# A change to a kernel

A Trainium2 kernel in raw Bass. Each change is traced through the code before it is run; then its result is given, and at the end why.

## The inputs

From the reference program:

~~~python
D_MODEL = 1024
BATCH = 1
SEQ = 1024
DEPTH = 2
DEC_BATCH = 8
DEC_SEQ = 8
PAST_LEN = 2048
PAGE_SIZE = 128
N_A = DEPTH // 2
N_B = DEPTH - N_A
D_RNN = D_MODEL
N_LRU_BLOCKS = 4
LRU_BW = D_RNN // N_LRU_BLOCKS
CONV_W = 4
C_GATE = 8.0
N_HEADS = 16
N_KV_HEADS = 4
HEAD_DIM = 64
GROUP = N_HEADS // N_KV_HEADS
WINDOW = 128
ATTN_BLOCK = WINDOW
N_BUCKETS = 32
MAX_DISTANCE = 128
D_FF = 3 * D_MODEL
FFN_CONV_W = 3
EPS = 1e-6
NEG_INF = -1e30
kernel_name = "yoco_rglru_swa_sink_convffn_step"
~~~

The reference program's inputs, by name, type and shape:

~~~text
x_prompt: float32 [1, 1024, 1024]
x_sample: float32 [8, 8, 1024]
state_lru_h: float32 [1, 8, 1024]
state_lru_conv: float32 [1, 8, 3, 1024]
state_ffn_conv: float32 [2, 8, 2, 3072]
cache_k_win: float32 [8, 128, 4, 64]
cache_v_win: float32 [8, 128, 4, 64]
a_norm: float32 [1, 1024]
a_w_in: float32 [1, 1024, 2048]
a_conv_w: float32 [1, 4, 1024]
a_conv_b: float32 [1, 1024]
a_gate_r_w: float32 [1, 4, 256, 256]
a_gate_r_b: float32 [1, 1024]
a_gate_i_w: float32 [1, 4, 256, 256]
a_gate_i_b: float32 [1, 1024]
a_lambda: float32 [1, 1024]
a_w_out: float32 [1, 1024, 1024]
kv_norm: float32 [1024]
w_kv: float32 [1024, 512]
b_kv: float32 [512]
k_norm: float32 [64]
b_norm: float32 [1, 1024]
w_q: float32 [1, 1024, 1024]
b_q: float32 [1, 1024]
q_norm: float32 [1, 64]
sinks: float32 [1, 16]
w_o: float32 [1, 1024, 1024]
b_o: float32 [1, 1024]
rel_bias: float32 [32, 16]
f_norm: float32 [2, 1024]
f_w_up: float32 [2, 1024, 6144]
f_conv_w: float32 [2, 3, 3072]
f_conv_b: float32 [2, 3072]
f_w_down: float32 [2, 3072, 1024]
~~~

## The kernel

This version passes the check below. Parts that the changes do not touch are left out, as marked.

~~~python
from contextlib import ExitStack
import numpy as np
import concourse.bass as bass
from concourse import mybir
P = 128
F32 = mybir.dt.float32
F32R = mybir.dt.float32r
ACT = mybir.ActivationFunctionType
ALU = mybir.AluOpType
AX_X = mybir.AxisListType.X
ds = bass.ds
D = 1024
SEQ = 1024
DEC_B = 8
DEC_T = 8
NS = DEC_B * DEC_T
T = SEQ + NS
KD = D // P
# ... lines 19 to 23 left out
HEADS = 16
KV_HEADS = 4
HD = 64
WIN = 128
NB = SEQ // WIN
LS = WIN + DEC_T
BUCKETS = 32
# ... lines 31 to 33 left out
SCALE = HD ** -0.5
CHUNKS = [(0, 384), (384, 384), (768, 320)]
FB = 6
NFB = FT // FB
FV = 384
# ... lines 39 to 42 left out
N_Q = N_KV + 2
N_O = N_Q + KD // 2
N_F1 = N_O + KD // 2
N_END = N_F1 + NFB * (FB + KD // 2)
(C_ANORM, C_CONVW, C_CONVB, C_RB, C_IB, C_LAM, C_KVN, C_BN, C_FN, C_BO, C_BQ, C_BKV, C_SCONV, C_SH) = \
# ... lines 48 to 54 stand in the diff
class Tally:
    def __init__(self, eng, sem):
        self.eng, self.sem, self.at = eng, sem, 0
    def mark(self, ins):
        ins.then_inc(self.sem, 1)
        self.at = self.at + 1
    def settle(self):
        self.eng.wait_ge(self.sem, self.at)
# ... lines 63 to 65 left out
def build(nc, A):
    with ExitStack() as ctx:
        def sem(name):
            return ctx.enter_context(nc.semaphore(name))
        base = (nc.sbuf_base + 63) // 64 * 64
        top = [base]
        def at(name, shape, dt, offset):
            return nc.alloc_sbuf_tensor_at(name, shape, dt, offset=offset)
        def take(name, shape, dt):
            offset = top[0]
            top[0] += (int(np.prod(shape[1:])) * 4 + 31) // 32 * 32
            return at(name, shape, dt, offset)
# ... lines 78 to 81 left out
        reg_h = top[0]
# ... lines 83 to 89 left out
        rstd = take("rstd", [P, T], F32)
        t1 = take("t1", [P, T], F32)
        t2 = take("t2", [P, T], F32)
        pcol = take("pcol", [P, KD, NPROW + 4], F32)
# ... lines 94 to 96 left out
        ident = take("ident", [P, P], F32)
        ones = take("ones", [P, P], F32)
        blockones = take("blockones", [P, P], F32)
        epst = take("epst", [P, 1], F32)
        qkn = take("qkn", [P, 2], F32)
        sp = take("sp", [P, 2, KD], F32)
        spt = take("spt", [P, 4, KD], F32)
# ... lines 104 to 110 stand in the diff
        xclo = at("xclo", [P, 2, T], F32R, reg_h + (KD + 2) * T * 4)
        xrows = at("xrows", [P, 9, D], F32, reg_h)
# ... lines 113 to 132 stand in the diff
        fout = at("fout", [18, D_FF], F32, reg_h)
        lout = at("lout", [LROW, D], F32, reg_h + D_FF * 4)
        ps = ctx.enter_context(nc.psum_tensor("ps", [P, 8, 512], F32))
# ... lines 136 to 138 left out
        bank_ready = [sem(f"bank_ready{b}") for b in range(6)]
        bank_free = [sem(f"bank_free{b}") for b in range(6)]
# ... lines 141 to 188 left out
        ck_in = sem("ck_in")
        cv_in = sem("cv_in")
        bias_in = [sem(f"bias_in{g}") for g in range(KV_HEADS)]
        sbias_in = sem("sbias_in")
        sink_in = sem("sink_in")
        prep_dve = sem("prep_dve")
        vnew_in = sem("vnew_in")
        hsq = sem("hsq")
        hmean = sem("hmean")
        hroot = sem("hroot")
        hnorm = sem("hnorm")
        prep_tr = sem("prep_tr")
        prep_cp = sem("prep_cp")
        qs_ready = sem("qs_ready")
        sc_ready = sem("sc_ready")
        sc_read = sem("sc_read")
        max_ready = sem("max_ready")
        exp_done = sem("exp_done")
# ... lines 207 to 220 stand in the diff
            return ps[:, b, 0:CHUNKS[c][1]]
        def sp_view(buf, hist):
            w = SEQ + hist
            return buf[:, 0:w], buf[:, w:w + DEC_B * (DEC_T + hist)].rearrange("p (b t) -> p b t", b=DEC_B)
        def gate_tiles(c, m):
            if m == 0:
                return t1[:, :], t2[:, :]
# ... lines 228 to 233 stand in the diff
            return w.rearrange("(k p) n -> p k n", p=P)[:, :, ds(col, P)]
        setup = [("x", tt, half) for tt in range(3) for half in range(2)]
        setup += [("x", tt, half) for tt in range(3, 6) for half in range(2)]
# ... lines 237 to 239 left out
        SET_BANK = [0, 1, 2, 3, 4, 5] + [0, 1, 2, 3, 4, 5] + [0, 1] + [2, 1, 4, 5, 2, 1] + [6, 7]
# ... lines 241 to 275 left out
        def end_out(m):
            tt, h = ends[m]
            w = P if tt < 8 else NS
# ... lines 279 to 284 stand in the diff
            if layer == 0:
                for m in range(2):
                    b = 6 + len(jobs) % 2
                    outs = [(ps[0:LROW, b, i * P:(i + 1) * P], lstash[:, 4 * m + i, :]) for i in range(4)]
                    jobs.append((outs, ps[0:LROW, b, :], lout[:, m * 512:(m + 1) * 512]))
            for m in range(FT // 4):
                b = 6 + len(jobs) % 2
                outs = [(ps[0:18, b, i * P:(i + 1) * P], fstash[:, 4 * m + i, :]) for i in range(4)]
                jobs.append((outs, ps[0:18, b, :], fout[:, m * 512:(m + 1) * 512]))
            return jobs
        def prep_jobs():
            jobs = []
            for m in range(4):
                outs = []
                for q in range(4):
                    blk, a = 2 * m + q // 2, q % 2
# ... lines 301 to 309 stand in the diff
                outs = []
                for q in range(4):
# ... lines 312 to 318 stand in the diff
            def token_rows(tt):
                if tt < 8:
                    src, dst = A["x_prompt"][0, tt * P:(tt + 1) * P, :], xrows[:, tt, :]
                else:
                    src, dst = A["x_sample"].rearrange("b t d -> (b t) d"), xrows[0:NS, 8, :]
                eng.dma_start(dst, src).then_inc(rows_in[tt], 16)
            def parameter_rows():
                rows = [(0, A["a_norm"]), (1, A["a_conv_w"][0]), (5, A["a_conv_b"]), (6, A["a_gate_r_b"]),
# ... lines 327 to 329 left out
                count = 0
                for r, src in rows:
                    eng.dma_start(prow[r:r + src.shape[0], :], src).then_inc(prm_in, 16)
                    count += 1
                bq = A["b_q"].rearrange("o (a e j d) -> o a e j d", a=2, e=2, j=4)
                for e in range(2):
                    for a in range(2):
                        dst = prow[14:15, a * 512:a * 512 + 512].rearrange("o (j e d) -> o j e d", j=4, e=2)[:, :, e, :]
                        eng.dma_start(dst, bq[:, a, e, :, :]).then_inc(prm_in, 16)
# ... lines 339 to 414 left out
            for t in range(KD):
                a, j, n, s = t // 4, t % 4, N_Q + t // 2, t % 2
                eng.wait_ge(lo_ready[s], n)
                for e in range(2):
                    dst = raw[s][:, :].rearrange("p (k e d) -> p k e d", k=KD, e=2)[:, :, e, :]
                    eng.dma_start(dst, wq[:, :, a, e, j, :]).then_inc(raw_ready[s], 16)
            def attention_data():
# ... lines 422 to 439 stand in the diff
                    eng.dma_start(vnew[:, r, :], kvrow[r * DEC_T:(r + 1) * DEC_T, 2, :]).then_inc(vnew_in, 16)
                for i, name in enumerate("kv"):
                    out = A[f"{name}_win_s"].rearrange("r w h d -> r w (h d)")
                    old = A[f"cache_{name}_win"].rearrange("r w h d -> r w (h d)")
                    eng.dma_start(out[:, 0:WIN - DEC_T, :], old[:, DEC_T:, :]).then_inc(win_out, 16)
# ... lines 445 to 448 left out
                eng.dma_start(A["v_win_p"][0].rearrange("w h d -> w (h d)"), vt[:, NB - 1, :]).then_inc(win_out, 16)
# ... lines 450 to 482 left out
        def _(pe):
# ... lines 484 to 714 left out
            jobs = prep_jobs()
            def prep_job(m):
                for o, i in jobs[m][0]:
                    last = pe.transpose(o, i, ident[0:i.shape[0], 0:i.shape[0]])
                last.then_inc(prep_tr, 1)
            for m in range(3):
                pe.wait_ge(bank_free[m], N_O)
                prep_job(m)
            head_stats(2 + KD - 2)
            for m in range(3, 6):
                pe.wait_ge(bank_free[m], N_O)
                if m == 4:
                    pe.wait_ge(hnorm, 2)
# ... lines 728 to 764 stand in the diff
                            pe.matmul(ps[o0:o0 + 32, 2 * e, c0:c0 + WIN], q, kct[h0:h0 + HD, a, r * WIN:(r + 1) * WIN],
                                      start=True, stop=True)
                            last[e] = pe.matmul(ps[o0:o0 + 32, 2 * e, c0 + WIN:c0 + LS], q, kf[h0:h0 + HD, a, new],
                                                start=True, stop=True)
                for e in range(2):
                    last[e].then_inc(sc_ready, 1)
# ... lines 771 to 828 stand in the diff
                for s in range(2):
                    unit(N_O + i, s, KD, nhi, nlo)
# ... lines 831 to 836 left out
            for b in range(6):
                pe.wait_ge(bank_free[b], N_END)
# ... lines 839 to 848 left out
        def _(act):
# ... lines 850 to 1025 left out
            def state_copy(layer, m):
                _, view, dst = state_jobs(layer)[m]
                act.wait_ge(fst_tr, STATE0[layer] + m + 1)
                act.activation(dst, view, ACT.Copy).then_inc(fst_cp, 1)
            def states_to_dram(layer):
# ... lines 1031 to 1034 left out
                if layer == 0:
                    for dst, lo, hi in ((A["lru_conv_p"][0, 0], 32, 35),
                                        (A["lru_conv_s"][0].rearrange("b w d -> (b w) d"), 0, 24),
                                        (A["lru_h_p"][0], 35, 36), (A["lru_h_s"][0], 24, 32)):
                        act.dma_start(dst, lout[lo:hi, :]).then_inc(states_out, 16)
            ffn(0, N_F0, 2, "")
            norm_hi(2, 2, [1, 2])
            def head_roots(i):
                for c in range(3):
                    act.wait_ge(hmean, 3 * i + c + 1)
                    if c == 0:
                        wait(act, hnorm, i if i < 3 else i - 1)
                    act.activation(root_buffer(i)[:, chunk(c)], bank(6 + (3 * i + c) % 2, c), ACT.Sqrt, bias=epst[:, 0:1])\
# ... lines 1048 to 1057 stand in the diff
                for c in range(3):
                    kv_out(0, s, c)
                prep(N_KV + 1, s, KD * P)
                act.wait_ge(bank_free[3 * s + 2], N_KV + 1)
# ... lines 1062 to 1068 stand in the diff
            head_roots(0)
            head_roots(1)
            def first_chunk(k):
# ... lines 1072 to 1098 left out
            jobs = prep_jobs()
            def prep_out(ms):
                for m in ms:
# ... lines 1102 to 1107 stand in the diff
                for c in range(3):
                    b = 3 * s + c
                    act.wait_ge(bank_ready[b], n + 1)
                    act.activation(qz[:, t, chunk(c)], bank(b, c), ACT.Identity, bias=pcol[:, t, C_BQ:C_BQ + 1])\
                       .then_inc(bank_free[b], 1)
                act.wait_ge(bank_free[3 * s + 2], n + 1)
# ... lines 1114 to 1116 left out
                act.activation(y[:, :], qz[:, t, :], ACT.Square).then_inc(hsq, 1)
# ... lines 1118 to 1122 left out
            prep_out(range(len(jobs)))
            def exps(i):
                a, e, b = steps[i]
# ... lines 1126 to 1161 stand in the diff
            residual(N_O + KD // 2 - 1, KD // 2 - 1, 3, KD * P, "f1", last=True, u=4)
            norm_hi(4, 3, [1, 2])
            ffn(1, N_F1, 4, "f1")
# ... lines 1165 to 1167 left out
            for m in range(len(ends)):
                if m % 2 == 0:
                    act.wait_ge(tr_ready, NSET + m + 1)
                    view, dst = end_out(m)
                    act.activation(dst, view, ACT.Copy).then_inc(tr_act, 1)
            act.wait_ge(states_out, 16 * 8)
        @block.vector
        def _(dve):
# ... lines 1176 to 1396 left out
            def ffn(layer, n0):
# ... lines 1398 to 1433 left out
                residual(nd, KD // 2 - 1, KD * P, last=(layer == 1), v=2 if layer == 0 else None, u=2,
                         gain=C_KVN)
            ffn(0, N_F0)
            dve.memset(strip_in_sb[BUCKETS:BUCKETS + 1, FV:FV + HEADS], 1.0).then_inc(strip_one, 1)
            norm(2, C_KVN, 2, [1, 2])
            def head_norm(i, tile_, gain):
                root = root_buffer(i)
                for c in range(3):
# ... lines 1442 to 1453 stand in the diff
                for s in range(2):
                    dve.wait_ge(bank_ready[3 * s + c], N_Q)
                norm(3, C_BN, None, [c], lambda k: prep(N_Q, 0, KD * P) if (c, k) == (0, 6) else None)
                if c == 0:
                    prep(N_Q, 1, KD * P)
            jobs = prep_jobs()
            for t in range(KD):
                if t == KD - 1:
                    head_norm(2 + t - 1, qz[:, t - 1, :], 0)
                prep(N_Q + t // 2 + 1, t % 2, KD * P)
# ... lines 1464 to 1472 stand in the diff
                g = 2 * a + e
# ... lines 1474 to 1533 stand in the diff
                src = qz[:, 4 * a:4 * a + 4, SEQ:T].rearrange("p j (r t) -> p r j t", r=DEC_B)
                dst = convin[:, 256 * a:256 * a + 256].rearrange("p (r j t) -> p r j t", r=DEC_B, j=4)
# ... lines 1536 to 1542 stand in the diff
                    dve.wait_ge(hroot, 3 * t + i + 1)
                    seq.mark(dve.reciprocal(root_buffer(t)[:, chunk(i)], root_buffer(t)[:, chunk(i)]))
                elif i == 3:
                    seq.settle()
                    dve.scalar_tensor_tensor(qz[:, KD - 1, :], qz[:, KD - 1, :], qkn[:, 0:1], root_buffer(t)[:, 0:T],
                                             ALU.mult, ALU.mult).then_inc(hnorm, 1)
# ... lines 1549 to 1566 stand in the diff
            with dve.Fori(0, KD // 2 - 1) as i:
                residual(N_O + i, i, KD * P, bias_col=C_BO)
            residual(N_F1 - 1, KD // 2 - 1, KD * P, bias_col=C_BO, v=3, u=4, gain=C_FN + 1)
            norm(4, C_FN + 1, 3, [1, 2])
            ffn(1, N_F1)
            for m in range(len(ends)):
                if m % 2 == 1:
                    dve.wait_ge(tr_ready, NSET + m + 1)
                    view, dst = end_out(m)
                    dve.tensor_copy(dst, view).then_inc(tr_dve, 1)
        @block.gpsimd
        def _(pool):
# ... lines 1579 to 1658 left out
            def ffn(layer):
                base = layer * FT
                with pool.Fori(0, FT) as f:
                    g = base + f
                    history(2, fcol[:, ds(f, 1), 20 * layer + F_S:20 * layer + F_S + 16], 2 * (KD + g), KD + g)
                    _, gs = sp_view(convin, 2)
                    gp, _ = sp_view(convin, 2)
                    pool.wait_ge(conv_done, 2 * (KD + g) + 2)
                    pool.tensor_copy(fstash[:, ds(f, 1), 0:2], gp[:, SEQ:SEQ + 2].rearrange("p (o w) -> p o w", o=1))
                    pool.tensor_copy(fstash[:, ds(f, 1), 2:18].rearrange("p o (b w) -> p (o b) w", b=DEC_B),
                                     gs[:, :, DEC_T:]).then_inc(stash_done, 1)
            pool.wait_ge(z_ready, KD)
            pool.wait_ge(hlast_done, KD)
            sum_squares(1, 1)
            ffn(0)
# ... lines 1674 to 1683 stand in the diff
                    w = pb[i % NPB][:, :, :].rearrange("p a b -> p (a b)")[:, 0:2 * LS].rearrange("p (h s) -> p h s", h=2)
# ... lines 1685 to 1691 stand in the diff
            ffn(1)
def onehot_strip():
    dist = (2 * WIN - 1) - np.arange(FV)
# ... lines 1695 to 1700 left out
    rows = np.zeros((BUCKETS + 1, FV), np.float32)
    rows[bucket[valid], np.arange(FV)[valid]] = 1.0
# ... lines 1703 to 1709 left out
def kernel(**inputs):
# ... lines 1711 to 1716 left out
    for name, a in [*inputs.items(), ("onehot", onehot_strip())]:
        a = _np.ascontiguousarray(a)
        arrays[f"in_{name}"] = a
        A[name] = nc.dram_tensor(f"in_{name}", a.shape, _mybir.dt.from_np(a.dtype), kind="ExternalInput").ap()
    for name, shape in _OUTS:
        A[name] = nc.dram_tensor(f"out_{name}", shape, _mybir.dt.float32, kind="ExternalOutput").ap()
# ... lines 1723 to 1725 left out
~~~

## The check

Each version is built for the chip and then run in the instruction-level simulator with its race detector on. The run must end, and the outputs must be finite and agree with the reference within bounds. A version can fail by a data race, a semaphore race, a deadlock, NaN or inf, wrong values, a read of memory that it has not written, or a refusal by the build. The simulator fills memory that was never written with NaN and refuses most reads of bytes that still belong to an earlier tile.

## Change 1, to the kernel above

~~~diff
--- before.py
+++ after.py
@@ -48,7 +48,10 @@
     (0, 1, 5, 6, 7, 8, 9, 10, 11, 13, 14, 15, 16, 40)
 NPROW = 48
 N_PRM, N_FRM = 18, 10
-NPB = 3
+NPB = 4
+KB = WIN + 1
+KS = NB * KB
+KT = KS + NS
 LROW = 36
 NFROW = 40
 F_W, F_B, F_S = 0, 3, 4
@@ -104,7 +107,7 @@
         h0a = take("h0a", [P, DEC_B], F32)
         sinkb = take("sinkb", [P, HEADS], F32)
         sinks_s = take("sinks_s", [P, KV_HEADS], F32)
-        stat = take("stat", [P, 8, 4 * NPB], F32)
+        stat = take("stat", [P, 3, 4 * NPB], F32)
         assert top[0] <= nc.sbuf_usable_end, top[0]
         z = at("z", [P, KD, T], F32, reg_h)
         xchi = at("xchi", [P, 2, T], F32R, reg_h + KD * T * 4)
@@ -113,20 +116,22 @@
         prow = xrows[NS:NS + NPROW, 8, :]
         frow = at("frow", [NFROW, D_FF], F32, reg_h + 9 * D * 4)
         qz = at("qz", [P, KD, T], F32, reg_h)
-        kf = at("kf", [P, 2, T], F32, reg_h + KD * T * 4)
-        vt = at("vt", [P, NB, 256], F32, reg_h + (KD + 2) * T * 4)
+        kf = at("kf", [P, 2, KT], F32, reg_h + KD * T * 4)
+        reg_v = reg_h + KD * T * 4 + 2 * KT * 4
+        vt = at("vt", [P, NB, 256], F32, reg_v)
         tlast = at("tlast", [P, 2, T], F32, reg_n + (2 * KD - 2) * T * 4)
         top[0] = reg_n
         bias = take("bias", [P, HEADS, 2 * WIN], F32)
         sbias = take("sbias", [P, KV_HEADS, LS], F32)
-        ck_pt = at("ck_pt", [P, 2, 512], F32, top[0])
+        vp = at("vp", [P, NB - 1, 256], F32, top[0])
         ck = take("ck", [P, DEC_B, 256], F32)
         kct = take("kct", [P, 2, DEC_B * WIN], F32)
         cv = take("cv", [P, DEC_B, 256], F32)
         vnew = take("vnew", [DEC_T, DEC_B, 256], F32)
         pb = [take("pb0", [P, 4, 2 * WIN], F32), take("pb1", [P, 4, 2 * WIN], F32),
-              y[:, 0:8 * WIN].rearrange("p (j s) -> p j s", j=4)]
-        pts = [take("pt", [P, 2, 512], F32), ck_pt]
+              y[:, 0:8 * WIN].rearrange("p (j s) -> p j s", j=4), t1[:, 0:8 * WIN].rearrange("p (j s) -> p j s", j=4)]
+        pts = [take("pt", [P, 2, 512], F32), t2[:, 0:1024].rearrange("p (h q) -> p h q", h=2),
+               rstd[:, 0:1024].rearrange("p (h q) -> p h q", h=2)]
         kvrow = take("kvrow", [P, 3, 256], F32)
         assert top[0] <= reg_h
         yrows = at("yrows", [P, 9, D], F32, reg_n)
@@ -207,14 +212,20 @@
         inv_ready = sem("inv_ready")
         p_ready = sem("p_ready")
         pt_ready = sem("pt_ready")
-        pt_copied = sem("pt_copied")
+        pt_act = sem("pt_act")
+        pt_dve = sem("pt_dve")
+        k_gap = sem("k_gap")
+        bias_sink = sem("bias_sink")
+        cache_gap = sem("cache_gap")
+        vp_zero = sem("vp_zero")
         o_ready = sem("o_ready")
         o_copied = sem("o_copied")
         qkv_ev = sem("qkv_ev")
         strip_dram = nc.dram_tensor("strip", [HEADS * P * FV], F32, kind="Internal").ap()
-        strip_in_sb = at("strip_in_sb", [BUCKETS + 1, FV + HEADS], F32, reg_h + (KD + 2) * T * 4)
-        ksq = at("ksq", [P, T], F32, reg_h + (KD + 2) * T * 4 + 4 * 960)
-        strip_sb2 = at("strip_sb2", [HEADS, FV], F32, reg_h + (KD + 2) * T * 4 + 4 * (FV + HEADS))
+        strip_in_sb = at("strip_in_sb", [BUCKETS + 1, FV + HEADS], F32, reg_v)
+        ksq = at("ksq", [P, T], F32, reg_v + 4 * 960)
+        strip_sb2 = at("strip_sb2", [HEADS, FV], F32, reg_v + 4 * (FV + HEADS))
+        assert reg_v + NB * 256 * 4 <= reg_h + 2 * FB * T * 4 and reg_v + 4 * 960 + T * 4 <= reg_h + 2 * FB * T * 4
         def chunk(c):
             return ds(CHUNKS[c][0], CHUNKS[c][1])
         def bank(b, c):
@@ -228,6 +239,8 @@
             if isinstance(c, int) and c == LRU_BLOCKS - 1:
                 return tlast[:, 0, :], tlast[:, 1, :]
             return tuple(z[:, ds(2 * c + 2 + i, 1), :].rearrange("p o t -> p (o t)") for i in range(2))
+        def blocks(ap):
+            return ap.rearrange("p (b c) -> p b c", c=KB)
         def requests(ap):
             return ap.rearrange("p (b t) -> p b t", b=DEC_B)
         def w_cols(w, col):
@@ -279,6 +292,23 @@
             return ps[0:w, m % 8, :], yrows[0:w, tt, 512 * h:512 * h + 512]
         steps = [(a, e, b) for a in range(2) for b in range(NB + 1) for e in range(2)]
         NSTEP = len(steps)
+        NPAIR = NSTEP // 2
+        halves = [(i, h) for i, (a, e, b) in enumerate(steps) for h in range(0 if b > 0 else 1, 2)]
+        PT_BANK = (4, 5, 7)
+        def halves_of(i):
+            return [m for m in range(len(halves)) if halves[m][0] == i]
+        def copied(m):
+            return (pt_act, m // 2 + 1) if m % 2 == 0 else (pt_dve, (m + 1) // 2)
+        def pt_buffer(i):
+            return pts[1] if i % 2 else pts[2 * (i // 2 % 2)]
+        def half_out(m):
+            i, h = halves[m]
+            bk, buf = PT_BANK[m % 3], pt_buffer(i)
+            if steps[i][2] < NB:
+                return ps[:, bk, :], buf[:, h, :]
+            if h == 0:
+                return ps[:, bk, 0:256], buf[:, 0, 0:256]
+            return ps[0:DEC_T, bk, 0:256], buf[0:DEC_T, 1, 0:256]
         STATE0 = [0, 8, 14]
         def state_jobs(layer):
             jobs = []
@@ -301,9 +331,9 @@
                     src = (t1, t2)[a]
                     outs.append((ps[:, m, q * P:(q + 1) * P], src[:, blk * P:(blk + 1) * P]))
                 jobs.append((outs, ps[:, m, :].rearrange("p (b c) -> p b c", b=2), vt[:, 2 * m:2 * m + 2, :]))
-            outs = [(ps[:, 4, a * P:(a + 1) * P], kf[:, a, SEQ - WIN:SEQ]) for a in range(2)]
+            outs = [(ps[:, 4, a * P:(a + 1) * P], kf[:, a, KS - WIN:KS]) for a in range(2)]
             jobs.append((outs, ps[:, 4, 0:256], kvrow[:, 0, :]))
-            outs = [(ps[0:NS, 5, a * P:(a + 1) * P], kf[:, a, SEQ:T]) for a in range(2)]
+            outs = [(ps[0:NS, 5, a * P:(a + 1) * P], kf[:, a, KS:KT]) for a in range(2)]
             outs += [(ps[0:NS, 5, 256 + a * P:256 + (a + 1) * P], (t1, t2)[a][:, SEQ:T]) for a in range(2)]
             jobs.append((outs, ps[0:NS, 5, :].rearrange("p (b c) -> p b c", b=2), kvrow[0:NS, 1:3, :]))
             for m in range(4):
@@ -312,7 +342,15 @@
                     r, a = 4 * (m % 2) + q, m // 2
                     outs.append((ps[:, (6 + m) % 8, q * P:(q + 1) * P], ck[:, r, a * P:(a + 1) * P]))
                 jobs.append((outs, ps[:, (6 + m) % 8, :], kct[:, m // 2, 512 * (m % 2):512 * (m % 2) + 512]))
+            for m in range(4):
+                outs, nb = [], 2 if m < 3 else 1
+                for q in range(2 * nb):
+                    blk, a = 2 * m + q // 2, q % 2
+                    outs.append((ps[0:WIN - 1, 2 + m, q * P:(q + 1) * P], (t1, t2)[a][:, blk * P + 1:(blk + 1) * P]))
+                jobs.append((outs, ps[0:WIN - 1, 2 + m, 0:256 * nb].rearrange("p (b c) -> p b c", b=nb),
+                             vp[0:WIN - 1, 2 * m:2 * m + nb, :]))
             return jobs
+        NPREP, NCK = 14, 10
         block = ctx.enter_context(nc.Block())
         @block.sync
         def _(eng):
@@ -422,18 +460,20 @@
                 eng.wait_ge(bank_ready[5], N_O)
                 eng.wait_ge(strip_out, 16)
                 cache = {n: A[f"cache_{n}_win"].rearrange("r w h d -> w r (h d)") for n in "kv"}
-                eng.dma_start(ck[:, :, :], cache["k"]).then_inc(ck_in, 16)
+                eng.dma_start(ck[1:WIN, :, :], cache["k"][1:WIN]).then_inc(ck_in, 16)
                 for g in range(KV_HEADS):
-                    src = bass.AP(strip_dram.tensor, WIN - 1 + 4 * g * P * FV, [[FV - 1, P], [P * FV, 4], [1, 2 * WIN]])
-                    eng.dma_start(bias[:, 4 * g:4 * g + 4, :], src).then_inc(bias_in[g], 16)
-                    if g == 0:
-                        eng.dma_start(cv[:, :, :], cache["v"]).then_inc(cv_in, 16)
+                    for c0, k0, w in ((WIN, WIN, WIN), (0, 1, WIN - 1)):
+                        src = bass.AP(strip_dram.tensor, WIN - 1 + k0 + 4 * g * P * FV,
+                                      [[FV - 1, P], [P * FV, 4], [1, w]])
+                        eng.dma_start(bias[:, 4 * g:4 * g + 4, c0:c0 + w], src).then_inc(bias_in[g], 16)
+                    if g == 1:
+                        eng.dma_start(cv[1:WIN, :, :], cache["v"][1:WIN]).then_inc(cv_in, 16)
                         for r in range(4):
                             for j in range(4):
-                                src = bass.AP(strip_dram.tensor, WIN - 1 + j * P * FV,
-                                              [[FV - 1, DEC_T], [4 * P * FV, KV_HEADS], [1, LS]])
+                                src = bass.AP(strip_dram.tensor, WIN + j * P * FV,
+                                              [[FV - 1, DEC_T], [4 * P * FV, KV_HEADS], [1, LS - 1]])
                                 p0 = 32 * r + DEC_T * j
-                                eng.dma_start(sbias[p0:p0 + DEC_T, :, :], src).then_inc(sbias_in, 16)
+                                eng.dma_start(sbias[p0:p0 + DEC_T, :, 1:LS], src).then_inc(sbias_in, 16)
                 eng.wait_ge(prep_dve, 3)
                 eng.wait_ge(prep_cp, 3)
                 for r in range(DEC_B):
@@ -728,37 +768,39 @@
                 prep_job(m)
             head_stats(2 + KD - 1)
             pe.wait_ge(ck_in, 16)
+            pe.wait_ge(cache_gap, 2)
             pe.wait_ge(hroot, 3 * (2 + KD))
-            for m in range(6, len(jobs)):
+            for m in range(6, NPREP):
                 if m >= 8:
                     pe.wait_ge(prep_dve if (m - 8) % 2 else prep_cp, (m - 8) // 2 + 1)
                 prep_job(m)
-            pe.wait_ge(prep_cp, len(jobs) // 2)
-            pe.wait_ge(prep_dve, len(jobs) // 2)
+            pe.wait_ge(prep_cp, NPREP // 2)
+            pe.wait_ge(prep_dve, NPREP // 2)
             pe.wait_ge(hnorm, 2 + KD // 2)
             def scores(p):
                 a, _, b = steps[2 * p]
-                if p == NSTEP // 4:
+                if p == NPAIR // 2:
                     pe.wait_ge(hnorm, 2 + KD)
                 if b == NB:
                     pe.wait_ge(qs_ready, a + 1)
-                if p >= 1:
-                    pe.wait_ge(sc_read, 2 * p)
+                if p >= 1 and (b == 0 or b == NB):
+                    pe.wait_ge(max_ready, 2 * p)
                 last = [None, None]
                 if b < NB:
-                    k0 = 0 if b > 0 else WIN
+                    k0, key = (0, (b - 1) * KB + 2) if b > 0 else (WIN - 1, 0)
                     for j in range(4):
+                        if p >= 1 and j % 2 == 0:
+                            pe.wait_ge(sc_read if j == 0 else max_ready, 2 * p)
                         for e in range(2):
                             h0 = HD * e
                             out = ps[:, 2 * e + j // 2, (j % 2) * 256 + k0:(j % 2) * 256 + 256]
                             last[e] = pe.matmul(out, qz[h0:h0 + HD, 4 * a + j, b * WIN:(b + 1) * WIN],
-                                                kf[h0:h0 + HD, a, (b - 1) * WIN + k0:(b + 1) * WIN],
-                                                start=True, stop=True)
+                                                kf[h0:h0 + HD, a, key:key + 256 - k0], start=True, stop=True)
                 else:
                     for e in range(2):
                         h0 = HD * e
                         for r in range(DEC_B):
-                            new = ds(SEQ + r * DEC_T, DEC_T)
+                            new = ds(KS + r * DEC_T, DEC_T)
                             q = convin[h0:h0 + HD, ds(256 * a + 32 * r, 32)]
                             o0 = 32 * (r % 4)
                             c0 = LS * (r // 4)
@@ -771,58 +813,61 @@
             def transposes(i):
                 a, e, b = steps[i]
                 pe.wait_ge(p_ready, i + 1)
-                if i >= 1:
-                    pe.wait_ge(pt_copied, i)
-                if b < NB:
-                    for h in range(0 if b > 0 else 1, 2):
+                flat = pb[i % NPB][:, :, :].rearrange("p a b -> p (a b)")
+                for m in halves_of(i):
+                    h, bk = halves[m][1], PT_BANK[m % 3]
+                    if m >= 3:
+                        done, count = copied(m - 3)
+                        pe.wait_ge(done, count)
+                    if b < NB:
                         for j in range(4):
-                            last = pe.transpose(ps[:, 4 + h, j * P:(j + 1) * P], pb[i % NPB][:, j, h * P:(h + 1) * P],
+                            last = pe.transpose(ps[:, bk, j * P:(j + 1) * P], pb[i % NPB][:, j, h * P:(h + 1) * P],
                                                 ident[:, :])
-                else:
-                    flat = pb[i % NPB][:, :, :].rearrange("p a b -> p (a b)")
-                    for h in range(2):
-                        pe.transpose(ps[:, 4, h * P:(h + 1) * P], flat[:, h * LS:h * LS + WIN], ident[:, :])
-                        last = pe.transpose(ps[0:DEC_T, 5, h * P:(h + 1) * P], flat[:, h * LS + WIN:(h + 1) * LS],
-                                            ident[:, :])
-                last.then_inc(pt_ready, 1)
+                    else:
+                        for g in range(2):
+                            if h == 0:
+                                last = pe.transpose(ps[:, bk, g * P:(g + 1) * P], flat[:, g * LS:g * LS + WIN], ident[:, :])
+                            else:
+                                last = pe.transpose(ps[0:DEC_T, bk, g * P:(g + 1) * P],
+                                                    flat[:, g * LS + WIN:(g + 1) * LS], ident[:, :])
+                    last.then_inc(pt_ready, 1)
             def values(p):
                 a, _, b = steps[2 * p]
-                pe.wait_ge(pt_copied, 2 * p + 2)
+                m = halves_of(2 * p + 1)[-1]
+                for done, count in (copied(m), copied(m - 1)):
+                    pe.wait_ge(done, count)
                 if p >= 1:
-                    pe.wait_ge(o_copied, 2 * p)
-                last = [None, None]
+                    pe.wait_ge(o_copied, p)
                 if b < NB:
                     for h in range(0 if b > 0 else 1, 2):
                         for e in range(2):
-                            h0, g = HD * e, 2 * a + e
-                            last[e] = pe.matmul(ps[h0:h0 + HD, 6 + e, :], vt[:, b - 1 + h, ds(g * HD, HD)], pts[e][:, h, :],
-                                                start=(h == 0 or b == 0), stop=(h == 1))
+                            h0, col = HD * e, ds((2 * a + e) * HD, HD)
+                            v = vp[:, b - 1, col] if h == 0 else vt[:, b, col]
+                            last = pe.matmul(ps[h0:h0 + HD, 6, :], v, pt_buffer(2 * p + e)[:, h, :],
+                                             start=(h == 0 or b == 0), stop=(h == 1))
                 else:
                     pe.wait_ge(cv_in, 16)
                     pe.wait_ge(vnew_in, 16 * DEC_B)
                     for e in range(2):
-                        h0, g = HD * e, 2 * a + e
-                        col = ds(g * HD, HD)
+                        h0, col, pt = HD * e, ds((2 * a + e) * HD, HD), pt_buffer(2 * p + e)
                         for r in range(DEC_B):
                             c0 = 32 * r
-                            pe.matmul(ps[h0:h0 + HD, 6 + e, c0:c0 + 32], cv[:, r, col], pts[e][:, 0, c0:c0 + 32],
+                            pe.matmul(ps[h0:h0 + HD, 6, c0:c0 + 32], cv[:, r, col], pt[:, 0, c0:c0 + 32],
                                       start=True, stop=False)
-                            last[e] = pe.matmul(ps[h0:h0 + HD, 6 + e, c0:c0 + 32], vnew[:, r, col],
-                                                pts[e][0:DEC_T, 1, c0:c0 + 32], start=False, stop=True)
-                for e in range(2):
-                    last[e].then_inc(o_ready, 1)
+                            last = pe.matmul(ps[h0:h0 + HD, 6, c0:c0 + 32], vnew[:, r, col],
+                                             pt[0:DEC_T, 1, c0:c0 + 32], start=False, stop=True)
+                last.then_inc(o_ready, 1)
             scores(0)
-            for p in range(NSTEP // 2):
-                if p + 1 < NSTEP // 2:
-                    scores(p + 1)
+            scores(1)
+            for p in range(NPAIR):
+                transposes(2 * p)
                 if p >= 1:
                     values(p - 1)
-                transposes(2 * p)
+                if p + 2 < NPAIR:
+                    scores(p + 2)
                 transposes(2 * p + 1)
-            values(NSTEP // 2 - 1)
-            pe.wait_ge(sc_read, NSTEP)
-            pe.wait_ge(pt_copied, NSTEP)
-            pe.wait_ge(o_copied, NSTEP)
+            values(NPAIR - 1)
+            pe.wait_ge(o_copied, NPAIR)
             unit(N_O, 0, KD, nhi, nlo, z_split(2))
             unit(N_O, 1, KD, nhi, nlo)
             with pe.Fori(1, KD // 2 - 1) as i:
@@ -1048,10 +1093,18 @@
                        .then_inc(hroot, 1)
             def kv_out(m, s, c):
                 b = 3 * s + c
-                dst = kf[:, s, chunk(c)] if m == 0 else (t1, t2)[s][:, chunk(c)]
+                bias_s = pcol[:, 2 * m + s, C_BKV:C_BKV + 1]
                 act.wait_ge(bank_ready[b], N_KV + m + 1)
-                act.activation(dst, bank(b, c), ACT.Identity, bias=pcol[:, 2 * m + s, C_BKV:C_BKV + 1])\
-                   .then_inc(bank_free[b], 1)
+                if m == 0:
+                    if c == 2:
+                        act.activation(kf[:, s, KS:KT], ps[:, b, 2 * WIN:2 * WIN + NS], ACT.Identity, bias=bias_s)
+                    nb = 3 if c < 2 else 2
+                    act.activation(blocks(kf[:, s, 0:KS])[:, 3 * c:3 * c + nb, 1:KB],
+                                   ps[:, b, 0:nb * WIN].rearrange("p (b q) -> p b q", b=nb), ACT.Identity, bias=bias_s)\
+                       .then_inc(bank_free[b], 1)
+                else:
+                    act.activation((t1, t2)[s][:, chunk(c)], bank(b, c), ACT.Identity, bias=bias_s)\
+                       .then_inc(bank_free[b], 1)
             act.wait_ge(strip_mm, 1)
             act.activation(strip_sb2[:, :], ps[0:HEADS, 7, 0:FV], ACT.Copy).then_inc(strip_cp, 1)
             for s in range(2):
@@ -1062,7 +1115,10 @@
                 if s == 0:
                     act.wait_ge(xn_lo, lo_base(3))
                     act.wait_ge(xn_lo_pool, lo_base_pool(3))
-                act.activation((y, ksq)[s][:, :], kf[:, s, :], ACT.Square).then_inc(hsq, 1)
+                sq = (y, ksq)[s]
+                act.activation(sq[:, SEQ:T], kf[:, s, KS:KT], ACT.Square)
+                act.activation(sq[:, 0:SEQ].rearrange("p (b q) -> p b q", b=NB), blocks(kf[:, s, 0:KS])[:, :, 1:KB],
+                               ACT.Square).then_inc(hsq, 1)
             act.wait_ge(strip_cp, 1)
             src = strip_sb2[:, :].rearrange("h (o v) -> h o v", o=1).broadcast_to([HEADS, P, FV])
             act.dma_start(strip_dram.rearrange("(h r v) -> h r v", h=HEADS, r=P), src).then_inc(strip_out, 16)
@@ -1102,6 +1158,8 @@
                     if m % 2 == 0:
                         _, view, dst = jobs[m]
                         act.wait_ge(prep_tr, m + 1)
+                        if m == NCK:
+                            act.wait_ge(vp_zero, 1)
                         act.activation(dst, view, ACT.Copy).then_inc(prep_cp, 1)
             for t in range(KD):
                 n, s = N_Q + t // 2, t % 2
@@ -1126,36 +1184,29 @@
                 st = stat[:, :, 4 * (i % NPB):4 * (i % NPB) + 4]
                 act.wait_ge(max_ready, i + 1)
                 if b < NB:
-                    k0 = 0 if b > 0 else WIN
-                    for j in range(4):
-                        w = pb[i % NPB][:, j, k0:]
-                        act.activation(w, w, ACT.Exp, bias=st[:, 1, j:j + 1], accum_out=st[:, 2, j:j + 1])
+                    rows = [pb[i % NPB][:, j, (0 if b > 0 else WIN - 1):] for j in range(4)]
                 else:
                     flat = pb[i % NPB][:, :, :].rearrange("p a b -> p (a b)")
-                    for h in range(2):
-                        w = flat[:, h * LS:(h + 1) * LS]
-                        act.activation(w, w, ACT.Exp, bias=st[:, 1, h:h + 1], accum_out=st[:, 2, h:h + 1])
-                m = 4 if b < NB else 2
-                act.activation(st[:, 3, 0:m], st[:, 4, 0:m], ACT.Exp).then_inc(exp_done, 1)
-            exps(0)
-            for i in range(NSTEP):
-                a, e, b = steps[i]
-                if i + 1 < NSTEP:
-                    exps(i + 1)
-                act.wait_ge(pt_ready, i + 1)
-                if i >= 2:
-                    act.wait_ge(o_ready, i - 1)
-                pt = pts[e]
-                if b < NB:
-                    if b > 0:
-                        act.activation(pt[:, 0, :], ps[:, 4, :], ACT.Copy)
-                    act.activation(pt[:, 1, :], ps[:, 5, :], ACT.Copy).then_inc(pt_copied, 1)
-                else:
-                    act.activation(pt[:, 0, 0:256], ps[:, 4, 0:256], ACT.Copy)
-                    act.activation(pt[0:DEC_T, 1, 0:256], ps[0:DEC_T, 5, 0:256], ACT.Copy).then_inc(pt_copied, 1)
+                    rows = [flat[:, h * LS:(h + 1) * LS] for h in range(2)]
+                for j, w in enumerate(rows):
+                    ins = act.activation(w, w, ACT.Exp, bias=st[:, 0, j:j + 1], scale=-1.0, accum_out=st[:, 1, j:j + 1])
+                ins.then_inc(exp_done, 1)
+            def copies(i):
+                if i == 2:
+                    act.wait_ge(hnorm, 2 + KD)
+                for m in halves_of(i):
+                    if m % 2 == 0:
+                        view, dst = half_out(m)
+                        act.wait_ge(pt_ready, m + 1)
+                        act.activation(dst, view, ACT.Copy).then_inc(pt_act, 1)
+            for n in range(NSTEP + 2):
+                if n < NSTEP:
+                    exps(n)
+                if n >= 2:
+                    copies(n - 2)
             act.wait_ge(win_out, 16 * (4 + 2 * DEC_B))
             for k in range(KD):
-                act.wait_ge(o_copied, NSTEP)
+                act.wait_ge(o_copied, NPAIR)
                 act.activation(nhi[:, k, :], qz[:, k, :], ACT.Copy).then_inc(z_hi, 1)
             with act.Fori(0, KD // 2 - 1) as i:
                 residual(N_O + i, i, 3, KD * P, "o")
@@ -1442,12 +1493,23 @@
                     dve.wait_ge(hroot, 3 * i + c + 1)
                     seq.mark(dve.reciprocal(root[:, chunk(c)], root[:, chunk(c)]))
                 seq.settle()
+                if gain == 1:
+                    dve.scalar_tensor_tensor(tile_[:, KS:KT], tile_[:, KS:KT], qkn[:, 1:2], root[:, SEQ:T],
+                                             ALU.mult, ALU.mult)
+                    keys = blocks(tile_[:, 0:KS])[:, :, 1:KB]
+                    dve.scalar_tensor_tensor(keys, keys, qkn[:, 1:2], root[:, 0:SEQ].rearrange("p (b q) -> p b q", b=NB),
+                                             ALU.mult, ALU.mult).then_inc(hnorm, 1)
+                    return
                 dve.scalar_tensor_tensor(tile_, tile_, qkn[:, gain:gain + 1], root[:, 0:T], ALU.mult, ALU.mult)\
                    .then_inc(hnorm, 1)
             for s in range(2):
                 prep(N_KV + 1, s, KD * P)
+            dve.tensor_scalar(qkn[:, 0:1], qkn[:, 0:1], SCALE, None, ALU.mult).then_inc(k_gap, 1)
             for s in range(2):
+                dve.wait_ge(hsq, s + 1)
+                dve.memset(blocks(kf[:, s, 0:KS])[:, :, 0:1], 0.0).then_inc(k_gap, 1)
                 head_norm(s, kf[:, s, :], 1)
+            dve.wait_ge(k_gap, 3)
             dve.wait_ge(hmean, 3)
             dve.wait_ge(hnorm, 2)
             for c in range(3):
@@ -1464,9 +1526,15 @@
                 if t < KD - 2:
                     head_norm(2 + t, qz[:, t, :], 0)
             dve.wait_ge(strip_out, 16)
+            dve.wait_ge(sink_in, 16 * 17)
+            dve.wait_ge(bank_ready[5], N_O)
+            dve.tensor_copy(bias[:, :, WIN - 1:WIN], sinkb[:, :].rearrange("p (h o) -> p h o", o=1)).then_inc(bias_sink, 1)
+            dve.tensor_copy(sbias[:, :, 0:1], sinks_s[:, :].rearrange("p (g o) -> p g o", o=1)).then_inc(bias_sink, 1)
             for m in range(1, len(jobs), 2):
                 _, view, dst = jobs[m]
                 dve.wait_ge(prep_tr, m + 1)
+                if m == NCK + 1:
+                    dve.wait_ge(vp_zero, 1)
                 dve.tensor_copy(dst, view).then_inc(prep_dve, 1)
             def before_exp(i):
                 a, e, b = steps[i]
@@ -1474,60 +1542,51 @@
                 st = stat[:, :, 4 * (i % NPB):4 * (i % NPB) + 4]
                 dve.wait_ge(sc_ready, i + 1)
                 if i >= NPB:
-                    dve.wait_ge(pt_ready, i - NPB + 1)
+                    dve.wait_ge(pt_ready, halves_of(i - NPB)[-1] + 1)
                 if b == 0:
-                    dve.wait_ge(bias_in[g], 16)
+                    dve.wait_ge(bias_in[g], 32)
+                if i == 0:
+                    dve.wait_ge(bias_sink, 2)
                 if i == 2 * NB:
                     dve.wait_ge(sbias_in, 16 * 16)
                 if i == 2:
                     dve.wait_ge(hmean, 3 * (2 + KD))
                 if b < NB:
-                    m, k0 = 4, (0 if b > 0 else WIN)
-                    sc = ps[:, 2 * e:2 * e + 2, :].rearrange("p a (j s) -> p (a j) s", j=2)[:, :, k0:]
-                    w = pb[i % NPB][:, :, k0:]
-                    bs = bias[:, 4 * g:4 * g + 4, k0:]
-                    sk = sinkb[:, 4 * g:4 * g + 4]
-                    dve.scalar_tensor_tensor(w, sc, SCALE, bs, ALU.mult, ALU.add).then_inc(sc_read, 1)
+                    k0 = 0 if b > 0 else WIN - 1
+                    parts = [(pb[i % NPB][:, j, k0:], ps[:, 2 * e + j // 2, (j % 2) * 256 + k0:(j % 2) * 256 + 256],
+                              bias[:, 4 * g + j, k0:]) for j in range(4)]
                 else:
-                    m = 2
-                    w = pb[i % NPB][:, :, :].rearrange("p a b -> p (a b)")[:, 0:2 * LS].rearrange("p (h s) -> p h s", h=2)
-                    for h in range(2):
-                        ins = dve.scalar_tensor_tensor(w[:, h, :], ps[:, 2 * e, h * LS:(h + 1) * LS], SCALE,
-                                                       sbias[:, g, :], ALU.mult, ALU.add)
-                    ins.then_inc(sc_read, 1)
-                dve.wait_ge(sc_read, i + 1)
-                seq.mark(dve.tensor_reduce(st[:, 0, 0:m], w, AX_X, ALU.max))
-                if i >= 1:
-                    after_exp(i - 1)
-                seq.settle()
-                if b < NB:
-                    seq.mark(dve.tensor_tensor(st[:, 0, 0:m], st[:, 0, 0:m], sk, ALU.max))
-                    seq.settle()
-                    seq.mark(dve.tensor_tensor(st[:, 4, 0:m], sk, st[:, 0, 0:m], ALU.subtract))
-                else:
-                    seq.mark(dve.tensor_scalar(st[:, 0, 0:m], st[:, 0, 0:m], sinks_s[:, g:g + 1], None, ALU.max))
-                    seq.settle()
-                    seq.mark(dve.tensor_scalar(st[:, 4, 0:m], st[:, 0, 0:m], -1.0, sinks_s[:, g:g + 1], ALU.mult,
-                                               ALU.add))
-                dve.tensor_scalar(st[:, 1, 0:m], st[:, 0, 0:m], -1.0, None, ALU.mult).then_inc(max_ready, 1)
+                    flat = pb[i % NPB][:, :, :].rearrange("p a b -> p (a b)")
+                    parts = [(flat[:, h * LS:(h + 1) * LS], ps[:, 2 * e, h * LS:(h + 1) * LS], sbias[:, g, :])
+                             for h in range(2)]
+                for j, (w, sc, bs) in enumerate(parts):
+                    ins = dve.tensor_tensor_reduce(w, sc, bs, -1.0, 3.0e38, ALU.add, ALU.min, st[:, 0, j:j + 1])
+                    if j == len(parts) // 2 - 1:
+                        ins.then_inc(sc_read, 1)
+                ins.then_inc(max_ready, 1)
             def after_exp(i):
                 a, e, b = steps[i]
                 st = stat[:, :, 4 * (i % NPB):4 * (i % NPB) + 4]
                 m = 4 if b < NB else 2
                 dve.wait_ge(exp_done, i + 1)
-                seq.mark(dve.tensor_tensor(st[:, 5, 0:m], st[:, 2, 0:m], st[:, 3, 0:m], ALU.add))
-                seq.settle()
-                dve.reciprocal(st[:, 6, 0:m], st[:, 5, 0:m]).then_inc(inv_ready, 1)
-            def take_out(i):
-                a, e, b = steps[i]
-                h0 = HD * e
-                dve.wait_ge(o_ready, i + 1)
-                src = ps[h0:h0 + HD, 6 + e, :]
+                dve.reciprocal(st[:, 2, 0:m], st[:, 1, 0:m]).then_inc(inv_ready, 1)
+            def copies(i):
+                if i == 2:
+                    dve.wait_ge(hnorm, 2 + KD)
+                for m in halves_of(i):
+                    if m % 2:
+                        view, dst = half_out(m)
+                        dve.wait_ge(pt_ready, m + 1)
+                        dve.tensor_copy(dst, view).then_inc(pt_dve, 1)
+            def take_out(p):
+                a, _, b = steps[2 * p]
+                dve.wait_ge(o_ready, p + 1)
+                src = ps[:, 6, :]
                 if b < NB:
-                    dst = qz[h0:h0 + HD, 4 * a:4 * a + 4, b * WIN:(b + 1) * WIN]
+                    dst = qz[:, 4 * a:4 * a + 4, b * WIN:(b + 1) * WIN]
                     dve.tensor_copy(dst, src.rearrange("p (j q) -> p j q", j=4)).then_inc(o_copied, 1)
                 else:
-                    dst = qz[h0:h0 + HD, 4 * a:4 * a + 4, SEQ:T].rearrange("p j (r t) -> p j r t", r=DEC_B)
+                    dst = qz[:, 4 * a:4 * a + 4, SEQ:T].rearrange("p j (r t) -> p j r t", r=DEC_B)
                     dve.tensor_copy(dst, src[:, 0:32 * DEC_B].rearrange("p (r j t) -> p j r t", r=DEC_B, j=4))\
                        .then_inc(o_copied, 1)
             def request_queries(a):
@@ -1536,7 +1595,6 @@
                 dve.tensor_copy(dst, src).then_inc(qs_ready, 1)
             dve.wait_ge(hnorm, 1 + KD)
             request_queries(0)
-            dve.wait_ge(sink_in, 16 * 17)
             def last_query_tile(i):
                 t = 2 + KD - 1
                 if i < 3:
@@ -1549,18 +1607,19 @@
                 elif i == 4:
                     dve.wait_ge(hnorm, 2 + KD)
                     request_queries(1)
-            before_exp(0)
-            for i in range(NSTEP):
-                if i + 1 < NSTEP:
-                    before_exp(i + 1)
-                else:
-                    after_exp(i)
-                if i >= 1:
-                    last_query_tile(i - 1)
-                if i >= 2:
-                    take_out(i - 2)
-            take_out(NSTEP - 2)
-            take_out(NSTEP - 1)
+            for n in range(NSTEP + 3):
+                if n < NSTEP:
+                    before_exp(n)
+                if 1 <= n <= NSTEP:
+                    after_exp(n - 1)
+                if n < 5:
+                    last_query_tile(n)
+                if 3 <= n < NSTEP + 3:
+                    copies(n - 3)
+                if n >= 6 and n % 2 == 0:
+                    take_out(n // 2 - 3)
+            take_out(NPAIR - 2)
+            take_out(NPAIR - 1)
             for k in range(KD):
                 dve.wait_ge(z_hi, KD + k + 1)
                 dve.tensor_tensor(nlo[:, k, :], qz[:, k, :], nhi[:, k, :].bitcast(F32), ALU.subtract).then_inc(z_lo, 1)
@@ -1674,10 +1733,15 @@
             sum_squares(2, 2)
             for c in range(3):
                 norm_lo(3, c)
+            pool.wait_ge(bank_ready[5], N_O)
+            pool.memset(ck[0:1, :, :], 0.0).then_inc(cache_gap, 1)
+            pool.memset(cv[0:1, :, :], 0.0).then_inc(cache_gap, 1)
+            pool.wait_ge(prep_tr, NCK)
+            pool.memset(vp[:, :, :], 0.0).then_inc(vp_zero, 1)
             for i in range(NSTEP):
                 a, e, b = steps[i]
                 m = 4 if b < NB else 2
-                inv = stat[:, 6, 4 * (i % NPB):4 * (i % NPB) + m].rearrange("p (j o) -> p j o", o=1)
+                inv = stat[:, 2, 4 * (i % NPB):4 * (i % NPB) + m].rearrange("p (j o) -> p j o", o=1)
                 if b < NB:
                     w = pb[i % NPB][:, :, (0 if b > 0 else WIN):]
                 else:
@@ -1685,7 +1749,7 @@
                 pool.wait_ge(inv_ready, i + 1)
                 pool.tensor_tensor(w, w, inv.broadcast_to([P, m, w.shape[2]]), ALU.mult).then_inc(p_ready, 1)
             pool.wait_ge(z_hi, KD + 1)
-            pool.wait_ge(o_copied, NSTEP)
+            pool.wait_ge(o_copied, NPAIR)
             sum_squares(3, 4)
             pool.memset(convin[:, 0:FFN_W - 1], 0.0)
             pool.wait_ge(fst_cp, STATE0[1])
~~~

### Trace

1. The diff, in order.
 - Constants: NPB 3→4, KB = 129, KS = 1032, KT = 1096.
 - `stat` shrinks to 3 rows of 16.
 - `kf` becomes [P, 2, 1096] with a gap column per block. `vt`, `strip_in_sb`, `ksq` and `strip_sb2` move to `reg_v`.
 - `vp` takes the offset of `ck`. `pb[3]` is t1, `pts` are pt, t2 and rstd.
 - New semaphores: pt_act, pt_dve, k_gap, bias_sink, cache_gap, vp_zero.
 - New helpers: `halves`, `copied`, `pt_buffer`, `half_out`. Prep jobs 10 to 13 go through banks 2 to 5.
 - DMAs: ck and cv rows 1 to 127, bias in two parts, sbias from column 1.
 - PE: scores, transposes (banks 4, 5, 7) and values (bank 6) are re-gated.
 - ACT: kv_out, squares, exps and copies. DVE: key norm, gaps, sink columns, fused reduce, copies, take_out. Pool: memsets and row 2 of `stat`.

2. Space and bounds. `vt` ends at 8704 + 2192 + 2048 = 12944 words past reg_h and `ksq` at 8704 + 2192 + 960 + 1088 = 12944. The limit is 12·1088 = 13056, so the assert holds. `stat` shrinks, and `vp` (7·256) fits inside the `ck` bytes (8·256).

3. Does the key window line up? For b = 1, `(b - 1) * KB + 2` = 2 and 256 columns run to 257: keys 1..127 of block 0 at 2..128, the gap at 129 in column 127, and block 1 at 130..257 in columns 128..255. For b = 7 the start is 776 and the end 1031, the last column before KS. For b = 0, `key` = 0 with width 129 lands in columns 127..255. The bias parts fill 128..255 and 0..126, and `bias[:, :, WIN - 1:WIN]` takes the sink. The dropped key 0 of the previous block lies 128 or more back for every query. This lines up.

4. Who writes the gaps before PE reads them? `dve.memset(blocks(kf[:, s, 0:KS])[:, :, 0:1], 0.0)` follows `hsq`, which ACT posts after filling that half of `kf`. `dve.wait_ge(k_gap, 3)` precedes all query norms, and PE waits `hnorm, 2 + KD // 2`, which comes later. The same k_gap wait covers the SCALE folded into `qkn[:, 0:1]`. Closed.

5. Could zeroing `vp` destroy `ck`? Pool waits `prep_tr, NCK` = 10, and jobs 6..9 are the `ck` transposes. Job 10 on ACT and job 11 on DVE wait `vp_zero`; jobs 12 and 13 follow on the same queues. Banks 2..5 of jobs 10..13 wait for the copies of jobs 2..5: m = 10 waits prep_cp 2, m = 13 waits prep_dve 3. Row 127 of `vp` stays zero, matching the sink column. Row 0 of `ck` is covered by cache_gap 2 on PE. Row 0 of `cv` is zeroed earlier on the Pool queue than `vp`, and PE passes vp_zero through the prep copies. Closed.

6. Is the softmax still right? The reduce stores −(score + bias) and its minimum, which is −max. Exp with scale −1 and that bias gives exp(x − max), and `accum_out` includes the sink column. Row 2 is the reciprocal that Pool reads. The reduce takes one PSUM and one SBUF tensor, which the Trainium skill's page on PSUM allows. Reuse of a `pb` slot waits `pt_ready` of step i − 4: step 4 waits for 1, step 6 for 4.

7. Are the score banks safe? For p = 1, j = 0 waits sc_read 2, meaning the first halves of steps 0 and 1 are read, so banks 0 and 2 are free. Then j = 2 waits max_ready 2, freeing banks 1 and 3. Decode and b = 0 wait max_ready 2p first. Transposed halves take banks 4, 5, 7 and wait for half m − 3. Those are separate from bank 6.

8. Does the pipeline start? steps 0 and 1 give halves 0 and 1, step 2 gives 2 and 3. DVE n = 4 needs scores(2), which waits max_ready 4 from n = 3. values(0) needs half 1, copied at DVE n = 4, and precedes scores(3), needed at n = 6. rstd as pts[2] is first written at step 2 after hnorm 2 + KD; t1 at step 3 follows the prep jobs. No cycle appears. The sink DMA issue is in left-out lines.

9. Is bank 6 handed over correctly? `values(p)` waits `o_copied, p`, and `take_out(p)` waits `o_ready, p + 1` and increments `o_copied` by 1. NSTEP = 2·9·2 = 36 and NPAIR = 18. DVE runs `for n in range(NSTEP + 3)`, n = 0..38, with `if n >= 6 and n % 2 == 0: take_out(n // 2 - 3)`.
 - n = 6: take_out(0), o_copied 1.
 - n = 20: take_out(7), o_copied 8.
 - n = 36: take_out(15), o_copied 16.
 - n = 38: take_out(16), o_copied 17.
 
 After the loop stand `take_out(NPAIR - 2)` and `take_out(NPAIR - 1)`, which are take_out(16) again and take_out(17). Pair 16 is taken out twice, for 19 increments in total.

10. Does the second take_out(16) matter, given that it would copy equal data? It waits only `o_ready, 17`, already met. The first copy raises o_copied to 17, which is exactly what `values(17)` waits for. Its other gate, the last halves of step 35, is met by copies(35) at n = 38 on DVE, ahead of the first take_out(16), and by ACT's copies. So PE is free to write bank 6, columns 0..255, all 128 partitions across e = 0 and 1, while DVE reads `ps[:, 6, :]`, columns 0..511, again for p = 16 (a = 1, b = 7). No wait orders that read against those matmuls. The Trainium skill's PSUM page says a TensorE write and a VectorE read of one bank and quadrant at once raise a collision and can return wrong data.

11. Is there a second consequence? The duplicate brings o_copied to 18, so ACT's `act.wait_ge(o_copied, NPAIR)`, PE's and Pool's waits can pass before take_out(17) has written `qz[:, 4:8, SEQ:T]`. ACT's `nhi[:, k, :]` copy of qz for k ≥ 4 is then unordered with that write. This comes after the bank 6 conflict.

12. Weighing: layout, sinks, zero rows and the start of the pipeline close. The duplicated take_out(16) leaves a DVE read of bank 6 unordered with the matmuls of values(17) on every schedule, because the count that releases PE comes from the first copy. Wrong values may follow from it, but the forecast is that the race detector reports the unordered access first.

Verdict before the run: it fails with a data race (chance of passing: 4 in 100).

### Result

The version failed with a data race.

~~~text
RaceCondition: Single-core race (core 0)
WRITE(qz_84) without proper synchronization with prior op WRITE(qz_84) which is DVE instruction #1329, but this WRITE is only synchronized with DVE instructions through #1326.
Prior Instruction I-11560 : DVE TensorCopy wait:S[o_ready]>=17 out=[dt.float32@qz_84_set+5248:[[8704, 128], [1088, 4], [1, 128]]] in=[dt.float32@ps_set+3072:[[4096, 128], [1, 512]]]  update:S[o_copied]++1
Current Instruction I-11562 : DVE TensorCopy wait:S[o_ready]>=17 out=[dt.float32@qz_84_set+5248:[[8704, 128], [1088, 4], [1, 128]]] in=[dt.float32@ps_set+3072:[[4096, 128], [1, 512]]]  update:S[o_copied]++1
~~~

## Trying a fix

Step 9 found it: I-11560 is `take_out(16)` at n = 38, I-11562 its repeat from `take_out(NPAIR - 2)`. Both wait `o_ready` 17, read `ps_set+3072` (bank 6), and write `qz_84_set+5248`, 4·1088 + 7·128. One call per pair is needed.

~~~diff
--- before.py
+++ after.py
@@ -1619,5 +1619,4 @@
                 if n >= 6 and n % 2 == 0:
                     take_out(n // 2 - 3)
-            take_out(NPAIR - 2)
             take_out(NPAIR - 1)
             for k in range(KD):
~~~

The loop now supplies pairs 0 to 16 and the tail pair 17, so `o_copied` ends at 18 = NPAIR. `values(17)` follows the only read of pair 16, and every wait for NPAIR covers the last write of `qz`. The shorter tail adds no wait. What remains is a fault that the stop hid: reuse of t1, t2, rstd and `y` after attention, or wrong values. The traced orders and masks close, so passing is likely. Chance of passing: 87 in 100.

The patched version passed the check.

The run confirms that calling `take_out` once per pair passes the whole check; the patched version was not run on a chip. The patch cures the fault: it removes a repeated copy and its extra increment, adds no wait, and gives up no overlap and no part of the change. No other printed line repeats a drain call. The run does not show separately that the early release of bank 6 would have given wrong values.

## Why change 1 failed

The deciding rule comes from the message: under the race detector, two DVE instructions that write the same bytes need synchronization even in program order. The kernel before the change needed none here, because its loop stopped at `take_out(NSTEP - 3)` and the two calls after it took the last two steps, so `take_out` wrote each block of `qz` once.

The two copies alone write equal data. On a chip the harm could come from the repeated read of bank 6, through step 10, and from the extra count, through step 11; that was not run.

The trace in hindsight. The forecast of a data race was right. Step 9 decided it, by running the loop to n = 38 and finding `take_out(16)` twice, with 19 increments. The message names the write of `qz` by both copies; step 10 passed over that pair and followed the bank 6 read against `values(17)`, and step 12's forecast that this would be reported first did not come about. That hazard and the early release of step 11 follow from the same duplicate line; the run stopped before showing either, and the patched version has neither, since the duplicate is gone. Step 8 left the sink DMA to left-out lines; the pass of the patched version settles that for the simulator.

To carry over. When a software-pipelined loop is re-timed, run its last trips by hand and list which drain calls the loop itself already makes before reading those left after it. A repeated call both rewrites its destination and raises the semaphore count that releases other engines.
